# A change to a kernel

A Trainium2 kernel in Tile. Each change is traced through the code before it is run; then its result is given, and at the end why.

## The inputs

From the reference program:

~~~python
D_MODEL = 1024
BATCH = 1
SEQ = 512
DEPTH = 2
CTX_LEN = 256
GRID_W = 64
SSD_D_INNER = 2 * D_MODEL
SSD_HEADDIM = 64
SSD_HEADS = SSD_D_INNER // SSD_HEADDIM
SSD_GROUPS = 8
SSD_HPG = SSD_HEADS // SSD_GROUPS
SSD_STATE = 128
SSD_CONV = 5
SSD_CHUNK = 128
SSD_GN = SSD_GROUPS * SSD_STATE
XBC_WIDTH = SSD_D_INNER + 2 * SSD_GN
POOL_WIDTH = D_MODEL
POOL_WINDOWS = (2, 4, 8, 16)
POOL_GROUP = POOL_WIDTH // len(POOL_WINDOWS)
FFN_HIDDEN = -(-(8 * D_MODEL) // (3 * 256)) * 256
IN_COLS = SSD_D_INNER + XBC_WIDTH + 2 * SSD_HEADS + POOL_WIDTH + 2 * D_MODEL
IN_SPLITS = (SSD_D_INNER,
             SSD_D_INNER + XBC_WIDTH,
             SSD_D_INNER + XBC_WIDTH + 2 * SSD_HEADS,
             SSD_D_INNER + XBC_WIDTH + 2 * SSD_HEADS + POOL_WIDTH)
EPS = 1e-6
kernel_name = "hybrid_ssd_pool_dit_block"
_drawn_inputs = setup_inputs
def setup_inputs(seed: int = 0) -> dict:
    key = jax.random.key(seed)
    ks = jax.random.split(key, 24)
    f32 = jnp.float32
    def nrm(k, shape, scale):
        return jax.random.normal(k, shape, f32) * scale
    H = SSD_HEADS
    dt0 = jnp.exp(jax.random.uniform(ks[10], (DEPTH, 2, H), f32, minval=math.log(1e-3), maxval=math.log(1e-1)))
    return {
        "x": nrm(ks[0], (BATCH, SEQ, D_MODEL), 1.0),
        "c": nrm(ks[1], (BATCH, D_MODEL), 1.0),
        "ctx": nrm(ks[2], (BATCH, CTX_LEN, D_MODEL), 1.0),
        "c_ctx": nrm(ks[3], (D_MODEL,), 1.0),
        "w_ada": nrm(ks[4], (DEPTH, D_MODEL, 6 * D_MODEL), 0.5 * D_MODEL ** -0.5),
        "b_ada": nrm(ks[5], (DEPTH, 6 * D_MODEL), 0.02),
        "g_mix": 1.0 + nrm(ks[6], (DEPTH, D_MODEL), 0.05),
        "w_in": nrm(ks[7], (DEPTH, D_MODEL, IN_COLS), D_MODEL ** -0.5),
        "conv_w": nrm(ks[8], (DEPTH, SSD_CONV, XBC_WIDTH), SSD_CONV ** -0.5),
        "conv_b": nrm(ks[9], (DEPTH, XBC_WIDTH), 0.02),
        "dt_bias": dt0 + jnp.log(-jnp.expm1(-dt0)),
        "a_log": jnp.log(jax.random.uniform(ks[11], (DEPTH, 2, H), f32, minval=1.0, maxval=16.0)),
        "d_skip": 1.0 + nrm(ks[12], (DEPTH, 2, H), 0.05),
        "ssd_norm_w": 1.0 + nrm(ks[13], (DEPTH, SSD_D_INNER), 0.05),
        "w_ssd_out": nrm(ks[14], (DEPTH, SSD_D_INNER, D_MODEL), SSD_D_INNER ** -0.5),
        "pool_w": nrm(ks[15], (DEPTH, len(POOL_WINDOWS), POOL_GROUP, POOL_GROUP), POOL_GROUP ** -0.5),
        "pool_scale": 1.0 + nrm(ks[16], (DEPTH, POOL_WIDTH), 0.1),
        "w_pool_out": nrm(ks[17], (DEPTH, POOL_WIDTH, D_MODEL), POOL_WIDTH ** -0.5),
        "w_out": nrm(ks[18], (DEPTH, D_MODEL, D_MODEL), D_MODEL ** -0.5),
        "g_ffn": 1.0 + nrm(ks[19], (DEPTH, D_MODEL), 0.05),
        "w_gate_up": nrm(ks[20], (DEPTH, D_MODEL, 2 * FFN_HIDDEN), D_MODEL ** -0.5),
        "w_down": nrm(ks[21], (DEPTH, FFN_HIDDEN, D_MODEL), FFN_HIDDEN ** -0.5),
        "g_final": 1.0 + nrm(ks[22], (D_MODEL,), 0.05),
    }
def setup_inputs(seed=0):
    import zlib
    import numpy as np
    out = dict(_drawn_inputs(seed))
    spreads = {}
    factors = {'ctx': 8.0,
     'c_ctx': 6.357,
     'g_mix': 2.716,
     'conv_b': 8.0,
     'd_skip': 8.0,
     'ssd_norm_w': 4.934,
     'pool_scale': 2.696,
     'g_ffn': 2.734}
    for name, (base, spread) in spreads.items():
        noise = np.random.default_rng([zlib.crc32(name.encode()), seed]).standard_normal(out[name].shape)
        drawn = base * np.exp(spread * noise) if base else spread * noise
        out[name] = __import__('jax').numpy.asarray(drawn.astype(out[name].dtype))
    for name, factor in factors.items():
        out[name] = (out[name] * factor).astype(out[name].dtype)
    return out
~~~

## The kernel

This version passes the check below. Parts that the changes do not touch are left out, as marked.

~~~python
from contextlib import ExitStack
import numpy as np
import concourse.bass as bass
import concourse.tile as tile
from concourse import mybir
from concourse._compat import with_exitstack
F32 = mybir.dt.float32
F32R = mybir.dt.float32r
AF = mybir.ActivationFunctionType
ALU = mybir.AluOpType
PSUM = bass.MemoryType.PSUM
DRAM = bass.MemoryType.DRAM
P = 128
LAT, CTX = 512, 256
W = LAT + CTX
KT = 8
CO = 514
CW = CO + CTX
GROUPS = 8
EPS = 1e-6
HID = 2816
HT = HID // P
FPARTS = ((0, 8), (8, 8), (16, 6))
C_GMIX, C_GFFN, C_CW, C_CB, C_D0, C_D1 = 0, 8, 16, 176, 208, 224
C_SW, C_PS, C_BADA, C_DTB, C_ALOG, C_GFIN = 240, 256, 264, 312, 313, 377
NPK = 385
M_ID, M_LE, M_GE, M_GT, M_LT, M_ONE, M_MEAN, M_GMEAN = (i * P for i in range(8))
# ... lines 28 to 30 left out
SLOT = 2600.0
class _W:
    def __init__(self, k, src, n, lo):
        self.k, self.src, self.n, self.lo, self.t = k, src, n, lo, None
    def get(self):
        if self.t is None:
            self.t = self.k.load_w(self.src, self.n, self.lo)
        return self.t
class _K:
    def __init__(self, ctx, tc):
        self.tc, self.nc = tc, tc.nc
        self.uid = 0
        self.side, self.t = [], 0.0
        self.cst = ctx.enter_context(self.pool("cst", 1))
        self.wp = ctx.enter_context(self.pool("wp", 2))
        self.ps = ctx.enter_context(tc.tile_pool(name="ps", bufs=1, space=PSUM))
        self.dr = ctx.enter_context(tc.tile_pool(name="dr", bufs=1, space=DRAM))
    def pool(self, name, bufs, side="left"):
        return self.tc.tile_pool(name=name, bufs=bufs, side=side, reuse_waits="tile")
    def nm(self, s):
        self.uid += 1
        return f"{s}_{self.uid}"
    def tile(self, pool, tag, bufs, shape, dt=F32):
        return pool.tile(shape, dt, tag=tag, bufs=bufs, name=self.nm(tag))
    def psum(self, tag):
        return self.ps.tile([P, 512], F32, tag=tag, bufs={"pl": 2, "py": 2}.get(tag, 1), name=self.nm(tag))
    def dscr(self, name, shape):
        return self.dr.tile(shape, F32, tag=name, name=name)
    def load_w(self, src, n, lo_eng):
        nc = self.nc
        raw = self.tile(self.wp, "raw", 3, [P, 1024])
        nc.sync.dma_start(raw[:, :n], src)
        hi = self.tile(self.wp, "whi", 2, [P, 1024], F32R)
        lo = self.tile(self.wp, "wlo", 2, [P, 1024], F32R)
        nc.scalar.copy(hi[:, :n], raw[:, :n])
        e = nc.vector if lo_eng == "V" else nc.gpsimd
        e.tensor_tensor(lo[:, :n], raw[:, :n], hi[:, :n].bitcast(F32), op=ALU.subtract)
        return hi, lo
    def W(self, src, n=1024, lo="V"):
        return _W(self, src, n, lo)
    def tick(self):
        self.t = 0.0
        for g in list(self.side):
            if next(g, StopIteration) is StopIteration:
                self.side.remove(g)
    def drain(self):
        while self.side:
            self.tick()
    def mm3(self, o, w, off, act, c0, c1, first, last, m=P):
        T = self.nc.tensor
        hi, lo = w.get()
        wh, wl = hi[:, off:off + m], lo[:, off:off + m]
        ah, al = act
        T.matmul(o, wh, ah[:, c0:c1], start=first, stop=False)
        T.matmul(o, wl, ah[:, c0:c1], start=False, stop=False)
        T.matmul(o, wh, al[:, c0:c1], start=False, stop=last)
        self.t += 3 * (c1 - c0) / 2.37
        if self.t >= SLOT:
            self.tick()
    def run(self, items, nxt=None):
        for i, it in enumerate(items):
            it["w"].get()
            n = items[i + 1]["w"] if i + 1 < len(items) else nxt
            if n is not None:
                n.get()
            acts, m = it["acts"], it.get("m", P)
            offs = it.get("offs") or [k * m for k in range(len(acts))]
            for c0, c1 in it["rg"]:
                if c0 >= LAT:
                    o = self.psum("pc")[:m, :c1 - c0]
                else:
                    o = self.psum("pl")[:m, :c1 - c0]
                for k, a in enumerate(acts):
                    self.mm3(o, it["w"], offs[k], a, c0, c1, k == 0, k == len(acts) - 1, m)
                it["ev"](o, c0, c1)
FULL = ((0, LAT), (LAT, W))
LATR = ((0, LAT),)
CTXR = ((LAT, W),)
HALVES = (((0, 256),), ((256, 512),))
@with_exitstack
def tile_hybrid_ssd_pool_dit(ctx, tc, xin, cond, wada, pk, win, wdt, wso, wpw, wpo, wo, wgu, wdn,
                             masks, rcount, out):
    nc = tc.nc
    V, A, G, T = nc.vector, nc.scalar, nc.gpsimd, nc.tensor
    K = _K(ctx, tc)
    ctx.enter_context(tc.manual_schedule(engines={mybir.EngineType.PE}))
    cst = K.cst
    mk = cst.tile([P, 8 * P], F32, name="mk")
    nc.sync.dma_start(mk[:], masks)
    ident = mk[:, M_ID:M_ID + P]
    epst = cst.tile([P, 1], F32, name="epst")
    V.memset(epst[:], EPS)
    cnd = cst.tile([P, KT, 2], F32, name="cnd")
    nc.sync.dma_start(cnd[:], cond)
    scnd = cst.tile([P, KT, 32], F32, name="scnd")
# ... lines 126 to 128 left out
    for l in range(2):
        t = cst.tile([P, NPK], F32, name=f"pk{l}")
        nc.sync.dma_start(t[:], pk[l])
        pks.append(t)
        mods.append(cst.tile([P, 6, KT, 2], F32, name=f"mod{l}"))
        d = cst.tile([P, 16], F32, name=f"dsk{l}")
        G.tensor_tensor(d[:], t[:, C_D0:C_D0 + 16], t[:, C_D1:C_D1 + 16], op=ALU.add)
        dsk.append(d)
        a = cst.tile([P, 64], F32, name=f"aneg{l}")
# ... lines 138 to 141 left out
    def adaln_section(l, s, pool, bufs):
        acc = K.psum("py")[:, :256]
        for k in range(KT):
            for hf in range(2):
                w = K.tile(pool, "wada", bufs, [P, 512])
                c0 = s * 1024 + hf * 512
                nc.sync.dma_start(w[:], wada[l, k * P:(k + 1) * P, c0:c0 + 512])
                for q in range(2):
                    j = 2 * hf + q
                    T.matmul(acc[32 * j:32 * j + 32, :], scnd[:, k, :], w[:, q * 256:(q + 1) * 256],
                             start=k == 0, stop=k == KT - 1, tile_position=(0, 32 * j), skip_group_check=True)
                yield
        row = K.tile(pool, "adarow", 1, [P, 256])
        V.tensor_copy(row[:], acc)
        yield
        tp = K.psum("py")
        for h in range(2):
            T.transpose(tp[:, h * P:(h + 1) * P], row[:, h * P:(h + 1) * P], ident)
        m = mods[l][:, s]
        b = pks[l][:, C_BADA + s * KT:C_BADA + (s + 1) * KT]
        for h in range(2):
            V.tensor_tensor(m[:, h::2, :],
                            tp[:, h * P:(h + 1) * P].rearrange("p (j c) -> p j c", c=32)[:, :, 0:2],
                            b[:, h::2].unsqueeze(2).to_broadcast([P, 4, 2]), op=ALU.add)
        if s in scaled:
            g = pks[l][:, scaled[s]:scaled[s] + KT].unsqueeze(2).to_broadcast([P, KT, 2])
            V.scalar_tensor_tensor(m, m, 1.0, g, op0=ALU.add, op1=ALU.mult)
        yield
    def adaln(secs, pool, bufs):
        for l, s in secs:
            yield from adaln_section(l, s, pool, bufs)
    class Rms:
        def __init__(self, pool, c0, c1):
            self.pool, self.c0, self.c1, self.acc = pool, c0, c1, None
        def add(self, t):
            c0, c1 = self.c0, self.c1
            q = K.tile(self.pool, "tmp", 4, [P, W])
            A.activation(q[:, c0:c1], t[:, c0:c1], AF.Square)
            if self.acc is None:
                self.acc = q
            else:
                G.tensor_tensor(self.acc[:, c0:c1], self.acc[:, c0:c1], q[:, c0:c1], op=ALU.add)
        def fin(self, mask):
            c0, c1 = self.c0, self.c1
            r = K.tile(self.pool, "tmp", 4, [P, W])
            for a in range(c0, c1, 512):
                b = min(c1, a + 512)
                o = K.psum("pcb")[:, :b - a]
                T.matmul(o, mk[:, mask:mask + P], self.acc[:, a:b], start=True, stop=True)
                A.activation(r[:, a:b], o, AF.Ln, bias=epst[:])
            A.activation(r[:, c0:c1], r[:, c0:c1], AF.Exp, scale=-0.5)
            return r
    def norm_apply(rms, xt, acts, l, s, j):
        c0, c1 = rms.c0, rms.c1
        r = rms.fin(M_MEAN)
        for k in range(KT):
            t = K.tile(rms.pool, "tmp", 4, [P, W])
            hi, lo = acts[k]
            sh = mods[l][:, s, k, j:j + 1]
            V.scalar_tensor_tensor(t[:, c0:c1], xt[k][:, c0:c1], mods[l][:, s + 1, k, j:j + 1], r[:, c0:c1],
                                   op0=ALU.mult, op1=ALU.mult)
            A.activation(hi[:, c0:c1], t[:, c0:c1], AF.Identity, bias=sh)
            V.scalar_tensor_tensor(lo[:, c0:c1], t[:, c0:c1], sh, hi[:, c0:c1].bitcast(F32),
                                   op0=ALU.add, op1=ALU.subtract)
    def norm_gen(rms, *a):
        yield
        norm_apply(rms, *a)
    def pairs(pool, n=KT):
        return [(K.tile(pool, "h", 16, [P, W], F32R), K.tile(pool, "h", 16, [P, W], F32R)) for _ in range(n)]
    def split(t, hi, lo, n):
        A.copy(hi[:, :n], t[:, :n])
        V.tensor_tensor(lo[:, :n], t[:, :n], hi[:, :n].bitcast(F32), op=ALU.subtract)
    def pool_path(l, acts, cx, dp, first, nxt):
        n = W if cx else LAT
        rg = FULL if cx else LATR
        mdram, D = [], {}
        with K.pool(f"pp{l}", 2) as pp:
            if cx:
                K.side.append(adaln([(0, 2), (0, 4), (0, 3), (0, 5)], pp, 3))
            us = []
            for i in range(2):
                u = pp.tile([P, 912], F32, tag="pu", name=K.nm("pu"))
# ... lines 224 to 230 left out
            def u_item(i):
                gi = i // 2
                u, ul = us[i % 2]
                def ev(o, c0, c1):
                    if c0 == 0:
                        A.copy(ul[:, :, 8:72], o.rearrange("p (r w) -> p r w", w=64))
                    else:
                        A.copy(u[:, 648:904], o)
                    if c1 == n:
                        fin()
                def fin():
                    if gi not in rcs:
                        rcs[gi] = K.tile(pp, "rc", 2, [P, W])
                        nc.sync.dma_start(rcs[gi][:, :n], rcount[gi:gi + 1, :n].to_broadcast([P, n]))
                    rc = rcs[gi]
                    s = K.tile(pp, "sw", 2, [P, 912])
                    e = 912 if cx else 640
                    V.tensor_tensor(s[:, :e - 1], u[:, :e - 1], u[:, 1:e], op=ALU.add)
                    ln = e - 1
                    for st in range(1, gi + 1):
                        sh = 1 << st
                        ln -= sh
                        G.tensor_tensor(s[:, :ln], s[:, :ln], s[:, sh:sh + ln], op=ALU.add)
                    pm = K.tile(pp, "pm", 2, [P, W])
                    o = 8 - (1 << gi)
                    r3 = lambda t: t[:, :LAT].rearrange("p (r w) -> p r w", w=64)
                    V.tensor_tensor(r3(pm), s[:, :640].rearrange("p (r w) -> p r w", w=80)[:, :, o:o + 64], r3(rc),
                                    op=ALU.mult)
                    V.tensor_tensor(r3(pm), r3(pm), ul[:, :, 8:72], op=ALU.subtract)
                    if cx:
                        V.tensor_tensor(pm[:, LAT:], s[:, 640 + o:640 + o + CTX], rc[:, LAT:], op=ALU.mult)
                        V.tensor_tensor(pm[:, LAT:], pm[:, LAT:], u[:, 648:904], op=ALU.subtract)
                    pms[i] = (K.tile(pp, "pq", 20, [P, W], F32R), K.tile(pp, "pq", 20, [P, W], F32R))
                    split(pm, *pms[i], n)
                return dict(w=first if i == 0 and first else K.W(win[l, 48 + i]), acts=acts, rg=rg, ev=ev)
            pww = {}
            def pw_item(gi, ct):
# ... lines 268 to 272 left out
                def ev(o, c0, c1):
                    if c0 == 0:
                        qs[qi] = (K.tile(pp, "pq", 20, [P, W], F32R), K.tile(pp, "pq", 20, [P, W], F32R),
                                  K.tile(pp, "pm", 2, [P, W]))
                    hi, lo, t = qs[qi]
                    A.activation(t[:, c0:c1], o, AF.Copy, scale=pks[l][:, C_PS + qi:C_PS + qi + 1])
                    if c1 == n:
                        split(t, hi, lo, n)
                return dict(w=pww[r], acts=[pms[2 * gi], pms[2 * gi + 1]], offs=[base, base + P], rg=rg, ev=ev)
            def gp_item(c):
                def ev(o, c0, c1):
                    if c0 == 0:
                        ths[c] = K.tile(pp, "th", 3, [P, W])
                    A.activation(ths[c][:, c0:c1], o, AF.Tanh, scale=0.5)
                return dict(w=K.W(win[l, 64 + c]), acts=acts, rg=rg, ev=ev)
            def po_item(c):
                def ev(o, c0, c1):
                    th = ths[c]
                    V.scalar_tensor_tensor(th[:, c0:c1], th[:, c0:c1], 1.0, o, op0=ALU.add, op1=ALU.mult)
                    if c1 == n:
                        d = K.dscr(f"m{c}", [P, W])
                        nc.sync.dma_start(d[:, :n], th[:, :n])
                        mdram.append(d)
                return dict(w=K.W(wpo[l, c]), acts=[qs[k][:2] for k in range(KT)], rg=rg, ev=ev)
            def dt_item():
                def ev(o, c0, c1):
                    if c0 == 0:
                        D["tp"] = tc.tile_pool(name=f"dtmp{l}", bufs=1, reuse_waits="tile")
                        D["tpp"] = D["tp"].__enter__()
                        D["raw"] = D["tpp"].tile([64, W], F32, name=K.nm("dtraw"))
                    A.activation(D["raw"][:, c0:c1], o, AF.Identity, bias=pks[l][:64, C_DTB:C_DTB + 1])
                return dict(w=K.W(wdt[l], 512), acts=acts, m=64, rg=FULL, ev=ev)
# ... lines 305 to 319 left out
    def dt_gen(l, D, dp):
        tp = D["tpp"]
        raw = D["raw"]
# ... lines 323 to 326 left out
        v = tp.tile([P, 384], F32, name=K.nm("dtv"))
        V.tensor_copy(v[:], t[:, :384])
        e = tp.tile([P, 384], F32, name=K.nm("dte"))
# ... lines 330 to 332 left out
        q = tp.tile([P, 384], F32, name=K.nm("dtq"))
# ... lines 334 to 336 left out
        dt = dp.tile([P, 6, 64], F32, name=K.nm("dt"))
        V.scalar_tensor_tensor(dt[:].rearrange("p a b -> p (a b)"), v[:], 0.0, q[:], op0=ALU.max, op1=ALU.add)
        da = tp.tile([P, 2, 6, 32], F32, name=K.nm("da"))
# ... lines 340 to 343 left out
        for _ in range(5):
# ... lines 345 to 349 left out
        aj = dp.tile([P, 6, 64], F32, name=K.nm("aj"))
# ... lines 351 to 354 left out
        dec = dp.tile([P, 2, 6, 32], F32, name=K.nm("dec"))
# ... lines 356 to 359 left out
        wend = dp.tile([P, 6, 64], F32, name=K.nm("wend"))
# ... lines 361 to 367 left out
        ar = tp.tile([64, W], F32, name=K.nm("ar"))
# ... lines 369 to 374 left out
        V.tensor_copy(ar[:, LAT:], t2[:64, :CTX])
        A.activation(er[:], ar[:], AF.Exp)
        nc.sync.dma_start(arow[:].rearrange("c r t -> r c t"), ar[:].rearrange("r (c t) -> r c t", t=P))
        nc.sync.dma_start(erow[:], er[:])
        D.update(dt=dt, aj=aj, dec=dec, wend=wend, arow=arow, erow=erow)
    def ssd_gen(l, g, cvs, z, D, pool, yndram):
        full = l == 0
        n = W if full else LAT
        x, B, C = (cvs["x0"], cvs["x1"]), cvs["B"], cvs["C"]
        h0 = 4 * g
        off = lambda c: P * c if c < 4 else CO + P * (c - 4)
        tok, cs, wts, dst = {}, {}, {}, {}
        order = (4, 5, 0, 1, 2, 3)
        eorder = order if full else order[2:]
        y = []
        bank = {}
        dirs = {3: (1,), 0: (0,)}
        def s1(c):
            o = off(c)
            tr = K.psum("ptr")
            for i, s in enumerate((x[0], x[1], B)):
                T.transpose(tr[:, i * P:(i + 1) * P], s[:, o:o + P], ident)
            tk = K.tile(pool, "tok", 6, [P, 384])
            A.copy(tk[:], tr[:, :384])
            tok[c] = tk
            xw = K.tile(pool, "xw", 2, [P, 2, 4, 64])
            ds = dirs.get(c, (0, 1))
            d0, nd = ds[0], len(ds)
            G.tensor_tensor(xw[:, d0:d0 + nd],
                            tk[:, :256].rearrange("p (h q) -> p h q", h=4).unsqueeze(1).to_broadcast([P, nd, 4, 64]),
                            D["wend"][:, c, :].rearrange("p (d h) -> p d h", d=2)[:, d0:d0 + nd, h0:h0 + 4]
                            .unsqueeze(3).to_broadcast([P, nd, 4, 64]), op=ALU.mult)
            cs[c] = xw
        def step(d, dst_, src, c):
            t = K.tile(pool, "sct", 2, [P, 256])
            G.tensor_tensor(t[:].rearrange("p (h q) -> p h q", h=4),
                            cs[src][:, d, :].rearrange("p (h q) -> p h q", h=4),
                            D["dec"][:, d, c, h0:h0 + 4].unsqueeze(2).to_broadcast([P, 4, 64]), op=ALU.mult)
            V.tensor_tensor(cs[dst_][:, d, :], cs[dst_][:, d, :], t[:], op=ALU.add)
        def s2(c):
            ds = dirs.get(c, (0, 1))
            c0, c1 = ds[0] * 256, (ds[-1] + 1) * 256
            xw = cs[c]
            st = K.psum("pst")
            T.matmul(st[:, c0:c1], tok[c][:, 256:384], xw[:].rearrange("p d h q -> p (d h q)")[:, c0:c1],
                     start=True, stop=True)
            s_ = K.tile(pool, "cs", 6, [P, 2, 256])
            A.copy(s_[:].rearrange("p d q -> p (d q)")[:, c0:c1], st[:, c0:c1])
            cs[c] = s_
            if c == 5:
                step(0, 5, 4, 5)
                step(1, 4, 5, 4)
            elif c in (0, 1, 2):
                step(0, c, 5 if c == 0 else c - 1, c)
            elif c == 3:
                for b in (3, 2, 1):
                    step(1, b, 4 if b == 3 else b + 1, b)
        def cb(c):
            o = off(c)
            ab = K.tile(pool, "ab", 3, [P, 2, 4, P])
            for d in range(2):
                r0 = d * 32 + h0
                nc.sync.dma_start(ab[:, d], D["arow"][c:c + 1, r0:r0 + 4, :].to_broadcast([P, 4, P]))
            ajv = D["aj"][:, c, :].rearrange("p (d h) -> p d h", d=2)[:, :, h0:h0 + 4]
            G.tensor_tensor(ab[:], ab[:], ajv.unsqueeze(3).to_broadcast([P, 2, 4, P]), op=ALU.subtract)
            abf = ab[:].rearrange("p d h i -> p d (h i)")
            V.tensor_tensor(abf[:, 0], abf[:, 0], abf[:, 1], op=ALU.min)
            A.activation(abf[:, 0], abf[:, 0], AF.Exp)
            tr = K.psum("pcb")
            T.matmul(tr[:, :P], B[:, o:o + P], C[:, o:o + P], start=True, stop=True)
            cm = K.tile(pool, "cbm", 2, [P, 2, P])
            V.tensor_tensor(cm[:], tr[:, :P].unsqueeze(1).to_broadcast([P, 2, P]),
                            mk[:, M_LE:M_LE + 2 * P].rearrange("p (a b) -> p a b", a=2), op=ALU.mult)
            wt = K.tile(pool, "wt", 3, [P, 4, P])
            for h in range(4):
                A.activation(wt[:, h], cm[:, 0], AF.Copy, scale=D["dt"][:, c, h0 + h:h0 + h + 1])
            for h in range(4):
                V.scalar_tensor_tensor(wt[:, h], cm[:, 1], D["dt"][:, c, 32 + h0 + h:33 + h0 + h],
                                       wt[:, h], op0=ALU.mult, op1=ALU.add)
            V.tensor_tensor(wt[:], wt[:], ab[:, 0], op=ALU.mult)
            wts[c] = wt
        def intra(c):
            if c == 4:
                bank["c"] = K.psum("py")
            if c == 0:
                bank[0], bank[1] = K.psum("py"), K.psum("py")
            for pr in range(2):
                o = (bank[pr][:, c * P:(c + 1) * P] if c < 4 else
                     bank["c"][:, pr * 256 + (c - 4) * P:pr * 256 + (c - 3) * P])
                for q in range(2):
                    h = 2 * pr + q
                    T.matmul(o[q * 64:(q + 1) * 64, :], tok[c][:, h * 64:(h + 1) * 64],
                             wts[c][:, h], start=True, stop=True, tile_position=(0, 64 * q), skip_group_check=True)
            if c in (3, 5):
                for pr in range(2):
                    if len(y) < 2:
                        y.append(K.tile(pool, "y", 2, [P, W]))
# ... lines 472 to 479 left out
        def inter(pr, d):
            ea = K.tile(pool, "ea", 2, [P, W])
            for q in range(2):
                r = d * 32 + h0 + 2 * pr + q
                nc.sync.dma_start(ea[q * 64:(q + 1) * 64, :n], D["erow"][r:r + 1, :n].to_broadcast([64, n]))
            yb = K.psum("py")
            for c in range(4):
                T.matmul(yb[:, c * P:(c + 1) * P], cs[sin[d][c]][:, d, pr * P:(pr + 1) * P],
                         C[:, c * P:(c + 1) * P], start=True, stop=True)
            V.tensor_tensor(ea[:, :LAT], ea[:, :LAT], yb[:], op=ALU.mult)
            G.tensor_tensor(y[pr][:, :LAT], y[pr][:, :LAT], ea[:, :LAT], op=ALU.add)
            if full:
                c = 5 if d == 0 else 4
                yb = K.psum("pcb")
                T.matmul(yb[:, :P], cs[sin[d][c]][:, d, pr * P:(pr + 1) * P],
                         C[:, off(c):off(c) + P], start=True, stop=True)
                V.tensor_tensor(ea[:, c * P:(c + 1) * P], ea[:, c * P:(c + 1) * P], yb[:, :P], op=ALU.mult)
                G.tensor_tensor(y[pr][:, c * P:(c + 1) * P], y[pr][:, c * P:(c + 1) * P],
                                ea[:, c * P:(c + 1) * P], op=ALU.add)
        lag = 3
        nE = len(eorder)
        sh = 0 if full else 2
        for t in range(3 + sh + nE + lag):
            if t < 6:
                s1(order[t])
            if 2 <= t < 8:
                s2(order[t - 2])
            i = t - 2 - sh
            if 0 <= i < nE:
                cb(eorder[i])
            i -= lag
            if 0 <= i < nE:
                intra(eorder[i])
            yield
        for pr in range(2):
            for d in range(2):
                inter(pr, d)
                yield
        rms = Rms(pool, 0, n)
        for pr in range(2):
            V.tensor_tensor(y[pr][:, :n], y[pr][:, :n], z[pr][:, :n], op=ALU.mult)
            rms.add(y[pr])
        yield
        yield
        r = rms.fin(M_GMEAN)
        for pr in range(2):
            i = 2 * g + pr
            V.scalar_tensor_tensor(y[pr][:, :n], y[pr][:, :n], pks[l][:, C_SW + i:C_SW + i + 1], r[:, :n],
                                   op0=ALU.mult, op1=ALU.mult)
            hi, lo = K.tile(pool, "yr", 2, [P, W], F32R), K.tile(pool, "yr", 2, [P, W], F32R)
            split(y[pr], hi, lo, n)
            dh, dl = K.dscr(f"ynh{i}", [P, W]), K.dscr(f"ynl{i}", [P, W])
            nc.sync.dma_start(dh[:, :n], hi[:, :n].bitcast(F32))
            nc.sync.dma_start(dl[:, :n], lo[:, :n].bitcast(F32))
            yndram.append((dh, dl))
    def final_gen(rms, xt):
        yield
        r = rms.fin(M_MEAN)
        c0, c1 = rms.c0, rms.c1
        for k in range(KT):
            V.scalar_tensor_tensor(xt[k][:, c0:c1], xt[k][:, c0:c1], pks[1][:, C_GFIN + k:C_GFIN + k + 1],
                                   r[:, c0:c1], op0=ALU.mult, op1=ALU.mult)
            nc.sync.dma_start(out[k * P:(k + 1) * P, c0:c1], xt[k][:, c0:c1])
    xd = [K.dscr(f"xs{k}", [P, W]) for k in range(KT)]
    def x_tiles(pool):
        return [K.tile(pool, "x", 8, [P, W]) for _ in range(KT)]
    hpool = K.pool("h0", 16, "right")
    hp = hpool.__enter__()
    h1 = pairs(hp)
    with K.pool("s0", 2) as sp:
        ada = adaln([(0, 1), (0, 0)], sp, 16)
        for _ in ada:
            pass
        xt = x_tiles(sp)
        rl, rc_ = Rms(sp, 0, LAT), Rms(sp, LAT, W)
        for k in range(KT):
            nc.sync.dma_start(xt[k][:], xin[k * P:(k + 1) * P, :])
        for k in range(KT):
            rl.add(xt[k])
        norm_apply(rl, xt, h1, 0, 0, 0)
        for k in range(KT):
            rc_.add(xt[k])
        norm_apply(rc_, xt, h1, 0, 0, 1)
    first = None
    for l in range(2):
        cx = l == 0
        n = W if cx else LAT
        rg = FULL if cx else LATR
        with K.pool(f"dp{l}", 1) as dp:
            w0 = K.W(win[l, 16 + 16])
            mdram, D = pool_path(l, h1, cx, dp, first, w0)
            gdram, yndram = [], []
            with K.pool(f"sd{l}", 2) as sd:
                ups = []
                for i in range(2):
                    u = sd.tile([P, 774], F32, tag="up", bufs=2, name=K.nm("up"))
                    for c0 in (0, 514, 772):
                        G.memset(u[:, c0:c0 + 2], 0.0)
                    ups.append(u)
                cnt = [0]
                def conv_item(ci, key, out_, w=None, lo="V"):
                    r = FULL if (cx or key != "C") else LATR
                    def ev(o, c0, c1):
                        if c0 == 0:
                            out_["u"] = ups[cnt[0] % 2]
                            cnt[0] += 1
                        u = out_["u"]
                        A.copy(u[:, 2:514] if c0 == 0 else u[:, 516:772], o)
                        if c1 != r[-1][1]:
                            return
                        e = CW if len(r) == 2 else LAT
                        t = K.tile(sd, "cv", 7, [P, CW])
                        cw = lambda i: pks[l][:, C_CW + i * 32 + ci:C_CW + i * 32 + ci + 1]
                        G.tensor_scalar(t[:, :e], u[:, 2:2 + e], cw(2), pks[l][:, C_CB + ci:C_CB + ci + 1],
                                        op0=ALU.mult, op1=ALU.add)
                        for i in (0, 1, 3, 4):
                            V.scalar_tensor_tensor(t[:, :e], u[:, i:i + e], cw(i), t[:, :e],
                                                   op0=ALU.mult, op1=ALU.add)
                        A.activation(t[:, :e], t[:, :e], AF.Silu)
                        out_[key] = t
                    return dict(w=w or K.W(win[l, 16 + ci], lo=lo), acts=h1, rg=r, ev=ev)
                def z_item(ci, zs):
                    def ev(o, c0, c1):
                        if c0 == 0:
                            zs.append(K.tile(sd, "z", 2, [P, W]))
                        A.activation(zs[-1][:, c0:c1], o, AF.Silu)
                    return dict(w=K.W(win[l, ci], lo="G"), acts=h1, rg=rg, ev=ev)
                def gate_item(c):
                    st = {}
                    def ev(o, c0, c1):
                        if c0 == 0:
                            st["t"] = K.tile(sd, "tmp", 4, [P, W])
                        A.activation(st["t"][:, c0:c1], o, AF.Tanh, scale=0.5)
                        if c1 == n:
                            d = K.dscr(f"g{c}", [P, W])
                            nc.sync.dma_start(d[:, :n], st["t"][:, :n])
                            gdram.append(d)
                    return dict(w=K.W(win[l, 56 + c]), acts=h1, rg=rg, ev=ev)
                def a_items(g, o, w=None):
                    return [conv_item(16 + g, "B", o, w), conv_item(2 * g, "x0", o, lo="G"),
                            conv_item(2 * g + 1, "x1", o), conv_item(24 + g, "C", o, lo="G")]
                cur = {}
                its = [a_items(0, cur, w0)]
                outs = [cur]
                zs = [[] for _ in range(GROUPS)]
                for g in range(GROUPS):
                    o = {}
                    outs.append(o)
                    its.append((a_items(g + 1, o) if g + 1 < GROUPS else []) +
                               [z_item(2 * g + i, zs[g]) for i in range(2)] +
                               ([gate_item(c) for c in range(KT)] if g + 1 == GROUPS else []))
                wn = K.W(wso[l, 0, 0])
                for j, it in enumerate(its):
                    if j > 0:
                        K.side.append(ssd_gen(l, j - 1, outs[j - 1], zs[j - 1], D, sd, yndram))
                    K.run(it, its[j + 1][0]["w"] if j + 1 < len(its) else wn)
                K.drain()
        qpool = K.pool(f"q{l}", 16, "left" if l == 0 else "right")
        qp = qpool.__enter__()
        with K.pool(f"ff{l}", 2) as sp:
            def loadyn(pool, i0):
                r = pairs(pool)
                for c0, c1 in rg:
                    for i in range(8):
                        for j in range(2):
                            nc.sync.dma_start(r[i][j][:, c0:c1].bitcast(F32), yndram[i0 + i][j][:, c0:c1])
                return r
# ... lines 647 to 649 left out
            def so0_item(c, w=None):
                def ev(o, c0, c1):
                    if c0 == 0:
                        p1[c] = K.tile(sp, "x", 8, [P, W])
                    A.copy(p1[c][:, c0:c1], o)
                return dict(w=w or K.W(wso[l, c, 0]), acts=yn0, rg=rg, ev=ev)
            merged = []
            def so1_item(c):
                def ev(o, c0, c1):
                    V.tensor_tensor(p1[c][:, c0:c1], p1[c][:, c0:c1], o, op=ALU.add)
                    if c1 < n:
                        return
                    th = K.tile(sp, "th", 2, [P, W])
                    nc.sync.dma_start(th[:, :n], gdram[c][:, :n])
                    m = K.tile(sp, "mt", 2, [P, W])
                    nc.sync.dma_start(m[:, :n], mdram[c][:, :n])
                    V.scalar_tensor_tensor(th[:, :n], th[:, :n], 1.0, p1[c][:, :n], op0=ALU.add, op1=ALU.mult)
                    G.tensor_tensor(th[:, :n], th[:, :n], m[:, :n], op=ALU.add)
                    hi, lo = pairs(hp, 1)[0]
                    A.activation(hi[:, :n], th[:, :n], AF.Copy, scale=0.5)
                    V.scalar_tensor_tensor(lo[:, :n], th[:, :n], 0.5, hi[:, :n].bitcast(F32),
                                           op0=ALU.mult, op1=ALU.subtract)
                    merged.append((hi, lo))
                return dict(w=K.W(wso[l, c, 1]), acts=yn1, rg=rg, ev=ev)
            xt = []
            def resid(c, s, o, c0, c1):
                j = 0 if c0 < LAT else 1
                V.scalar_tensor_tensor(xt[c][:, c0:c1], o, mods[l][:, s, c, j:j + 1], xt[c][:, c0:c1],
                                       op0=ALU.mult, op1=ALU.add)
            def wo_item(c, r, rms, w=None):
                def ev(o, c0, c1):
                    resid(c, 2, o, c0, c1)
                    rms.add(xt[c])
                return dict(w=w or K.W(wo[l, c]), acts=merged, rg=r, ev=ev)
            splits = (LATR, CTXR) if cx else HALVES
            nw = K.W(wo[l, 0])
            K.run([so0_item(c, wn if c == 0 else None) for c in range(KT)] + [so1_item(c) for c in range(KT)], nw)
            for k in range(KT):
                xt.append(K.tile(sp, "x", 8, [P, W]))
                nc.sync.dma_start(xt[k][:, :n], xin[k * P:(k + 1) * P, :n] if l == 0 else xd[k][:, :n])
            h2 = pairs(qp)
            rmss = [Rms(sp, *r[0]) for r in splits]
            gw0 = K.W(wgu[l, 0])
            for i, r in enumerate(splits):
                nw2 = K.W(wo[l, 0]) if i == 0 else gw0
                K.run([wo_item(c, r, rmss[i], nw if c == 0 else None) for c in range(KT)], nw2)
                nw = nw2
                K.side.append(norm_gen(rmss[i], xt, h2, l, 3, 0 if r[0][0] < LAT else 1))
            if l == 0:
                K.side.append(adaln([(1, s) for s in (1, 0, 2, 4, 3, 5)], sp, 3))
            gus, act = {}, {}
            def gu_items(i, r, w=None):
                def ev_a(o, c0, c1):
                    if c0 == r[0][0]:
                        gus[i] = K.tile(sp, "th", 2, [P, W])
                    A.activation(gus[i][:, c0:c1], o, AF.Silu)
                def ev_b(o, c0, c1):
                    sa = gus[i]
                    if i not in act:
                        act[i] = pairs(hp, 1)[0]
                    hi, lo = act[i]
                    V.tensor_tensor(sa[:, c0:c1], sa[:, c0:c1], o, op=ALU.mult)
                    if c1 == r[-1][1]:
                        a, b = r[0][0], c1
                        A.copy(hi[:, a:b], sa[:, a:b])
                        V.tensor_tensor(lo[:, a:b], sa[:, a:b], hi[:, a:b].bitcast(F32), op=ALU.subtract)
                return [dict(w=w or K.W(wgu[l, i]), acts=h2, rg=r, ev=ev_a),
                        dict(w=K.W(wgu[l, HT + i]), acts=h2, rg=r, ev=ev_b)]
            def dn_item(p, c, r, rms):
                f0, fn = FPARTS[p]
                def ev(o, c0, c1):
                    resid(c, 5, o, c0, c1)
                    if rms:
                        rms.add(xt[c])
                return dict(w=K.W(wdn[l, c, :, f0 * P:(f0 + fn) * P], fn * P),
                            acts=[act[k] for k in range(f0, f0 + fn)], rg=r, ev=ev)
            for p, (f0, fn) in enumerate(FPARTS):
                its = []
                i0 = f0
                if p == 0:
                    for j, r in enumerate(splits):
                        for i in range(2):
                            its += gu_items(i, r, gw0 if i == 0 and j == 0 else None)
                    i0 = 2
                for i in range(i0, f0 + fn):
                    its += gu_items(i, rg)
                K.run(its)
                if p < 2:
                    K.run([dn_item(p, c, rg, None) for c in range(KT)])
                else:
                    rmss = [Rms(sp, *r[0]) for r in splits]
                    if l == 0:
                        h1 = pairs(qp)
                        first = K.W(win[1, 48])
                    for i, r in enumerate(splits):
                        K.run([dn_item(p, c, r, rmss[i]) for c in range(KT)], first if l == 0 and i == 1 else None)
                        if l == 0:
                            K.side.append(norm_gen(rmss[i], xt, h1, 1, 0, i))
                        else:
                            K.side.append(final_gen(rmss[i], xt))
                        if i == 0 and l == 0:
                            for k in range(KT):
                                nc.sync.dma_start(xd[k][:, :LAT], xt[k][:, :LAT])
                    K.drain()
        hpool.__exit__(None, None, None)
        hpool, hp = qpool, qp
    hpool.__exit__(None, None, None)
_ORDER = ["xin", "cond", "wada", "pk", "win", "wdt", "wso", "wpw", "wpo", "wo", "wgu", "wdn", "masks", "rcount"]
def _tiles(w):
    k, n = w.shape
    return np.ascontiguousarray(w.reshape(k // P, P, n // P, P).transpose(2, 1, 0, 3).reshape(n // P, P, k))
def _pc(v):
    return v.reshape(-1, P).T
def _pack(i):
# ... lines 764 to 774 left out
        for d, c0 in enumerate((C_D0, C_D1)):
# ... lines 776 to 790 left out
    f["wo"] = np.stack([_tiles(i["w_out"][l]) for l in range(2)])
    f["wgu"] = np.stack([_tiles(i["w_gate_up"][l]) for l in range(2)])
    f["wdn"] = np.stack([_tiles(i["w_down"][l]) for l in range(2)])
# ... lines 794 to 798 left out
    for gi, kk in enumerate((2, 4, 8, 16)):
        for c0, reps, ln in ((0, 8, 64), (LAT, 1, CTX)):
            t = np.arange(ln)
            cnt = np.clip(t + kk // 2, 0, ln) - np.clip(t - kk // 2, 0, ln)
            rc[gi, c0:c0 + reps * ln] = np.tile(1.0 / cnt, reps)
    f["rcount"] = rc
    return {k: np.ascontiguousarray(v) for k, v in f.items()}
def kernel(**inputs):
# ... lines 807 to 811 left out
    for name in _ORDER:
        a = packed[name]
        arrays[f"in_{name}"] = a
        args.append(nc.dram_tensor(f"in_{name}", a.shape, mybir.dt.from_np(a.dtype), kind="ExternalInput").ap())
    args.append(nc.dram_tensor("out_0", (1024, LAT), F32, kind="ExternalOutput").ap())
# ... lines 817 to 822 left out
~~~

## The check

Each version is built for the chip and then run in the instruction-level simulator with its race detector on. The run must end, and the outputs must be finite and agree with the reference within bounds. A version can fail by a data race, a semaphore race, a deadlock, NaN or inf, wrong values, a read of memory that it has not written, or a refusal by the build. The simulator fills memory that was never written with NaN and refuses most reads of bytes that still belong to an earlier tile. Tile gives a tile its slot at its first write; tiles of one tag take their slots in the order in which the code first writes them, while other ready work may be reordered; a deadlock over slots is found when the kernel is built. The race detector takes semaphore waits and drains, with what follows from them, as order. Queue order serves between TensorE's matmuls and transposes, except in the row-tile case below; on another engine it does not order a compute instruction's write after an earlier compute instruction's read, whatever the distance. It also counts as data races, when nothing orders them, two engines on one PSUM bank and 32-partition quadrant, reads included; two matmuls from different row tiles of one tiling mode into one bank and quadrant; and two Pool instructions in which different Q7 cores both read or both write the same 16 partitions, the cores being counted from each operand's start partition. A wait on an engine's compute instruction covers its earlier compute instructions. Most reads of SBUF or PSUM bytes last written under another tensor's name are refused, padding included.

## Change 1, to the kernel above

~~~diff
--- before.py
+++ after.py
@@ -62,9 +62,10 @@
         nc.sync.dma_start(raw[:, :n], src)
         hi = self.tile(self.wp, "whi", 2, [P, 1024], F32R)
         lo = self.tile(self.wp, "wlo", 2, [P, 1024], F32R)
-        nc.scalar.copy(hi[:, :n], raw[:, :n])
-        e = nc.vector if lo_eng == "V" else nc.gpsimd
-        e.tensor_tensor(lo[:, :n], raw[:, :n], hi[:, :n].bitcast(F32), op=ALU.subtract)
+        with self.tc.high_priority():
+            nc.scalar.copy(hi[:, :n], raw[:, :n])
+            e = nc.vector if lo_eng == "V" else nc.gpsimd
+            e.tensor_tensor(lo[:, :n], raw[:, :n], hi[:, :n].bitcast(F32), op=ALU.subtract)
         return hi, lo
     def W(self, src, n=1024, lo="V"):
         return _W(self, src, n, lo)
@@ -171,8 +172,9 @@
         for l, s in secs:
             yield from adaln_section(l, s, pool, bufs)
     class Rms:
-        def __init__(self, pool, c0, c1):
-            self.pool, self.c0, self.c1, self.acc = pool, c0, c1, None
+        def __init__(self, pool, c0, c1, eng=V):
+            self.pool, self.c0, self.c1, self.acc, self.eng = pool, c0, c1, None, eng
+            self.r = None
         def add(self, t):
             c0, c1 = self.c0, self.c1
             q = K.tile(self.pool, "tmp", 4, [P, W])
@@ -180,20 +182,27 @@
             if self.acc is None:
                 self.acc = q
             else:
-                G.tensor_tensor(self.acc[:, c0:c1], self.acc[:, c0:c1], q[:, c0:c1], op=ALU.add)
-        def fin(self, mask):
+                self.eng.tensor_tensor(self.acc[:, c0:c1], self.acc[:, c0:c1], q[:, c0:c1], op=ALU.add)
+        def fin(self, mask, early=False):
             c0, c1 = self.c0, self.c1
             r = K.tile(self.pool, "tmp", 4, [P, W])
+            self.r = r
             for a in range(c0, c1, 512):
                 b = min(c1, a + 512)
                 o = K.psum("pcb")[:, :b - a]
                 T.matmul(o, mk[:, mask:mask + P], self.acc[:, a:b], start=True, stop=True)
-                A.activation(r[:, a:b], o, AF.Ln, bias=epst[:])
-            A.activation(r[:, c0:c1], r[:, c0:c1], AF.Exp, scale=-0.5)
-            return r
+                ld = A.preload_act_table_set("natural_log_exp_and_others")
+                pass
+                if True:
+                    A.activation(r[:, a:b], o, AF.Ln, bias=epst[:])
+                A.activation(r[:, a:b], r[:, a:b], AF.Exp, scale=-0.5)
+                yield
     def norm_apply(rms, xt, acts, l, s, j):
         c0, c1 = rms.c0, rms.c1
-        r = rms.fin(M_MEAN)
+        if rms.r is None:
+            for _ in rms.fin(M_MEAN):
+                pass
+        r = rms.r
         for k in range(KT):
             t = K.tile(rms.pool, "tmp", 4, [P, W])
             hi, lo = acts[k]
@@ -394,8 +403,12 @@
             tr = K.psum("ptr")
             for i, s in enumerate((x[0], x[1], B)):
                 T.transpose(tr[:, i * P:(i + 1) * P], s[:, o:o + P], ident)
-            tk = K.tile(pool, "tok", 6, [P, 384])
-            A.copy(tk[:], tr[:, :384])
+            f = full or c < 4
+            if f:
+                T.matmul(tr[:, 384:512], B[:, o:o + P], C[:, o:o + P], start=True, stop=True)
+            e = 512 if f else 384
+            tk = K.tile(pool, "tok", 6, [P, 512])
+            A.copy(tk[:, :e], tr[:, :e])
             tok[c] = tk
             xw = K.tile(pool, "xw", 2, [P, 2, 4, 64])
             ds = dirs.get(c, (0, 1))
@@ -430,7 +443,6 @@
                 for b in (3, 2, 1):
                     step(1, b, 4 if b == 3 else b + 1, b)
         def cb(c):
-            o = off(c)
             ab = K.tile(pool, "ab", 3, [P, 2, 4, P])
             for d in range(2):
                 r0 = d * 32 + h0
@@ -440,10 +452,8 @@
             abf = ab[:].rearrange("p d h i -> p d (h i)")
             V.tensor_tensor(abf[:, 0], abf[:, 0], abf[:, 1], op=ALU.min)
             A.activation(abf[:, 0], abf[:, 0], AF.Exp)
-            tr = K.psum("pcb")
-            T.matmul(tr[:, :P], B[:, o:o + P], C[:, o:o + P], start=True, stop=True)
             cm = K.tile(pool, "cbm", 2, [P, 2, P])
-            V.tensor_tensor(cm[:], tr[:, :P].unsqueeze(1).to_broadcast([P, 2, P]),
+            G.tensor_tensor(cm[:], tok[c][:, 384:512].unsqueeze(1).to_broadcast([P, 2, P]),
                             mk[:, M_LE:M_LE + 2 * P].rearrange("p (a b) -> p a b", a=2), op=ALU.mult)
             wt = K.tile(pool, "wt", 3, [P, 4, P])
             for h in range(4):
@@ -499,12 +509,12 @@
         lag = 3
         nE = len(eorder)
         sh = 0 if full else 2
-        for t in range(3 + sh + nE + lag):
+        for t in range(max(8, 1 + sh + nE + lag)):
             if t < 6:
                 s1(order[t])
             if 2 <= t < 8:
                 s2(order[t - 2])
-            i = t - 2 - sh
+            i = t - 1 - sh
             if 0 <= i < nE:
                 cb(eorder[i])
             i -= lag
@@ -515,13 +525,14 @@
             for d in range(2):
                 inter(pr, d)
                 yield
-        rms = Rms(pool, 0, n)
+        rms = Rms(pool, 0, n, G)
         for pr in range(2):
             V.tensor_tensor(y[pr][:, :n], y[pr][:, :n], z[pr][:, :n], op=ALU.mult)
             rms.add(y[pr])
         yield
         yield
-        r = rms.fin(M_GMEAN)
+        yield from rms.fin(M_GMEAN)
+        r = rms.r
         for pr in range(2):
             i = 2 * g + pr
             V.scalar_tensor_tensor(y[pr][:, :n], y[pr][:, :n], pks[l][:, C_SW + i:C_SW + i + 1], r[:, :n],
@@ -534,7 +545,9 @@
             yndram.append((dh, dl))
     def final_gen(rms, xt):
         yield
-        r = rms.fin(M_MEAN)
+        for _ in rms.fin(M_MEAN):
+            pass
+        r = rms.r
         c0, c1 = rms.c0, rms.c1
         for k in range(KT):
             V.scalar_tensor_tensor(xt[k][:, c0:c1], xt[k][:, c0:c1], pks[1][:, C_GFIN + k:C_GFIN + k + 1],
@@ -547,18 +560,19 @@
     hp = hpool.__enter__()
     h1 = pairs(hp)
     with K.pool("s0", 2) as sp:
-        ada = adaln([(0, 1), (0, 0)], sp, 16)
-        for _ in ada:
-            pass
         xt = x_tiles(sp)
         rl, rc_ = Rms(sp, 0, LAT), Rms(sp, LAT, W)
         for k in range(KT):
             nc.sync.dma_start(xt[k][:], xin[k * P:(k + 1) * P, :])
-        for k in range(KT):
-            rl.add(xt[k])
+        for r_ in (rl, rc_):
+            for k in range(KT):
+                r_.add(xt[k])
+        for r_ in (rl, rc_):
+            for _ in r_.fin(M_MEAN):
+                pass
+        for _ in adaln([(0, 1), (0, 0)], sp, 16):
+            pass
         norm_apply(rl, xt, h1, 0, 0, 0)
-        for k in range(KT):
-            rc_.add(xt[k])
         norm_apply(rc_, xt, h1, 0, 0, 1)
     first = None
     for l in range(2):
@@ -616,8 +630,8 @@
                             gdram.append(d)
                     return dict(w=K.W(win[l, 56 + c]), acts=h1, rg=rg, ev=ev)
                 def a_items(g, o, w=None):
-                    return [conv_item(16 + g, "B", o, w), conv_item(2 * g, "x0", o, lo="G"),
-                            conv_item(2 * g + 1, "x1", o), conv_item(24 + g, "C", o, lo="G")]
+                    return [conv_item(16 + g, "B", o, w), conv_item(24 + g, "C", o, lo="G"),
+                            conv_item(2 * g, "x0", o), conv_item(2 * g + 1, "x1", o, lo="G")]
                 cur = {}
                 its = [a_items(0, cur, w0)]
                 outs = [cur]
@@ -680,7 +694,7 @@
                 def ev(o, c0, c1):
                     resid(c, 2, o, c0, c1)
                     rms.add(xt[c])
-                return dict(w=w or K.W(wo[l, c]), acts=merged, rg=r, ev=ev)
+                return dict(w=w or K.W(wo[l, c], lo="V" if r is splits[0] else "G"), acts=merged, rg=r, ev=ev)
             splits = (LATR, CTXR) if cx else HALVES
             nw = K.W(wo[l, 0])
             K.run([so0_item(c, wn if c == 0 else None) for c in range(KT)] + [so1_item(c) for c in range(KT)], nw)
@@ -689,16 +703,16 @@
                 nc.sync.dma_start(xt[k][:, :n], xin[k * P:(k + 1) * P, :n] if l == 0 else xd[k][:, :n])
             h2 = pairs(qp)
             rmss = [Rms(sp, *r[0]) for r in splits]
-            gw0 = K.W(wgu[l, 0])
+            gw0 = K.W(wgu[l, 0], lo="G")
             for i, r in enumerate(splits):
-                nw2 = K.W(wo[l, 0]) if i == 0 else gw0
+                nw2 = K.W(wo[l, 0], lo="G") if i == 0 else gw0
                 K.run([wo_item(c, r, rmss[i], nw if c == 0 else None) for c in range(KT)], nw2)
                 nw = nw2
                 K.side.append(norm_gen(rmss[i], xt, h2, l, 3, 0 if r[0][0] < LAT else 1))
             if l == 0:
                 K.side.append(adaln([(1, s) for s in (1, 0, 2, 4, 3, 5)], sp, 3))
             gus, act = {}, {}
-            def gu_items(i, r, w=None):
+            def gu_items(i, r, w=None, lo="V"):
                 def ev_a(o, c0, c1):
                     if c0 == r[0][0]:
                         gus[i] = K.tile(sp, "th", 2, [P, W])
@@ -713,15 +727,15 @@
                         a, b = r[0][0], c1
                         A.copy(hi[:, a:b], sa[:, a:b])
                         V.tensor_tensor(lo[:, a:b], sa[:, a:b], hi[:, a:b].bitcast(F32), op=ALU.subtract)
-                return [dict(w=w or K.W(wgu[l, i]), acts=h2, rg=r, ev=ev_a),
-                        dict(w=K.W(wgu[l, HT + i]), acts=h2, rg=r, ev=ev_b)]
+                return [dict(w=w or K.W(wgu[l, i], lo=lo), acts=h2, rg=r, ev=ev_a),
+                        dict(w=K.W(wgu[l, HT + i], lo=lo), acts=h2, rg=r, ev=ev_b)]
             def dn_item(p, c, r, rms):
                 f0, fn = FPARTS[p]
                 def ev(o, c0, c1):
                     resid(c, 5, o, c0, c1)
                     if rms:
                         rms.add(xt[c])
-                return dict(w=K.W(wdn[l, c, :, f0 * P:(f0 + fn) * P], fn * P),
+                return dict(w=K.W(wdn[l, c, :, f0 * P:(f0 + fn) * P], fn * P, "G" if r is splits[1] else "V"),
                             acts=[act[k] for k in range(f0, f0 + fn)], rg=r, ev=ev)
             for p, (f0, fn) in enumerate(FPARTS):
                 its = []
@@ -729,7 +743,7 @@
                 if p == 0:
                     for j, r in enumerate(splits):
                         for i in range(2):
-                            its += gu_items(i, r, gw0 if i == 0 and j == 0 else None)
+                            its += gu_items(i, r, gw0 if i == 0 and j == 0 else None, "G")
                     i0 = 2
                 for i in range(i0, f0 + fn):
                     its += gu_items(i, rg)
~~~

### Trace

1. The diff, hunk by hunk.
 - `load_w`: the hi copy and lo subtract go under `high_priority()`. Tags `raw`, `whi`, `wlo` are unchanged.
 - `Rms`: new `eng` (default V) and `self.r`. `fin` becomes a generator that preloads an activation table set, takes Exp per 512-column piece and yields after each piece.
 - `norm_apply`: runs `fin` only if `rms.r` is None.
 - `s1`: adds a matmul of B and C into `tr[:, 384:512]` (tag `ptr`). `tok` grows from 384 to 512 columns, 6 slots.
 - `cb`: loses its `pcb` matmul. `cm` is now made by G from `tok[c][:, 384:512]`.
 - Step loop: `range(max(8, 1 + sh + nE + lag))`, with `cb` one step earlier.
 - `ssd_gen` tail: `Rms(..., G)` and `yield from rms.fin`.
 - `final_gen`: exhausts `fin`.
 - Start-up: both Rms sums and both `fin` calls precede `adaln`.
 - `a_items`: order B, C, x0, x1.
 - The lo engine changes for several weights.

2. `load_w`. Does priority reorder first writes within a tag? `raw` is written by the DMA outside the block; `hi` and `lo` keep code order within their tags, and each has one writer. The subtract reads `raw` and `hi`, whose writes precede it. G reads only SBUF here. It closes.

3. `fin` in the start-up pool, tag `tmp`, 4 slots. `rl`: acc takes one slot, the q tiles rotate, then `rc_` adds its acc. Live tiles are two accs, and each `fin` adds one r. After `rl.fin`, `rl.acc` has had its last read, so its slot frees; after `rc_.fin` likewise. The two r tiles leave two slots for the `t` tiles of `norm_apply`. No cycle. Each bound `r[:, a:b]` is written by Ln before Exp reads it; for (512, 768) the loop makes one piece.

4. `s1`, PSUM. `tr` is one bank of 512 fp32. Three transposes fill 0:384, then the matmul with start=True writes 384:512. Does its start destroy the transposes? The Trainium skill's PSUM page states that `first_mm` clears bits and not data over the bank, and nothing here accumulates afterwards. The copy reads `:e` with e = 512 only when the matmul ran. For l = 1, c = 4 and 5 have f False, and `eorder` leaves those out of `cb`, so columns 384:512 are never read there. C is LAT-only in that layer, and `off(c)` for c < 4 stays below 512. Sound.

5. `cb` and G. `cm` reads SBUF `tok` and `mk`, both legal for Pool. `cb(eorder[i])` runs at t = i + 1 + sh. For l = 0, `s1(order[i])` ran at t = i. For l = 1, i = 0 gives c = 0 at t = 3, and `s1(0)` ran at t = 2. The tile exists in each case. `tok` slots: six chunks, six slots, and intra for a chunk is three steps after its `cb`. No excess within a group.

6. Loop length. l = 0: max(8, 10) = 10 steps, where the old count was 12. `intra` runs at t = 4..9, so all six chunks finish. For l = 1: max(8, 10) = 10, with `cb` at t = 3..6 and `intra` at t = 6..9. `s2(3)` is at t = 7 and precedes `inter`. The chunk work is complete.

7. What does the shorter loop move? Next calls 1..10 run the loop, 11..14 run the four `inter` calls, and call 15 runs `V.tensor_tensor(y[pr][:, :n], y[pr][:, :n], z[pr][:, :n], ...)`. Before it was call 17. `z` is the list `zs[j - 1]`, filled by `z_item` inside the same `K.run(its[j])` that ticks this generator: `zs.append(...)` in the ev at c0 == 0, and columns 512:768 only in the ev at c0 == 512. Does call 15 come after both evs of the second z item?

8. Ticks for l = 0. One CTX mm3 adds 3·256/2.37 = 324.05, one LAT mm3 adds 648.1. Eight units of 324.05 are 2592.4, below SLOT = 2600, so a tick needs 9 units, or 10 if a LAT mm3 steps over from 8. An item is 8 LAT mm3 (2 units each), then 8 CTX mm3 (1 each). Carry after an item, with its ticks:
 - 0 → 5 (2), 5 → 1 (3), 1 → 7 (2), 7 → 3 (3)
 - 3 → 8 (2), 8 → 3 (3)
 - 2 → 7 (2), 4 → 8 (2), 6 → 1 (3)
 The four items of `its[0]` therefore end at 3 or 8 from any start, and six items return to the same value. Each full run of six items gives 15 ticks.

9. Run 1 with carry 3. Items B, C, x0, x1, z0 tick 2, 3, 2, 3, 2, total 12. z1 starts at carry 8: tick 13 after its first LAT mm3, tick 14 after five more, two LAT mm3 leave 4, the LAT ev runs and appends `z[1]`, then five CTX mm3 give 9 and tick 15. Three CTX mm3 remain, so the ev for 512:768 has not run. Call 15 reads `z[1][:, :768]` when only 0:512 were written. The write of 512:768 comes later in program order, so no dependency can make this read wait for it. The old call 17 fell after the run's 15 ticks, when both evs were done.

10. Carry 8 instead: ticks 3, 2, 3, 2, 3 total 13; z1 starts at carry 3, and tick 15 falls in its eighth LAT mm3, before the ev, so `z[1]` does not exist and the build stops on an index error. Which carry holds depends on the end of `pool_path`, in left-out lines. A drain that ticks sets `self.t` to 0, and 0 → 5 → 1 → 7 → 3 gives carry 3.

11. The bytes in question: tag `z` has two slots in pool `sd`. For group 0, columns 512:768 of the second slot were written by nobody under that name; a later group meets the previous group's z tile there. A read of either is refused.

12. The remaining places. Layer 1: three full items and three LAT items make 120 units, at most 14 ticks, so call 15 falls in the next run, after both z items. The `a_items` order keeps all four keys set before the generator starts. The lo engines G and V both read SBUF only. `final_gen` runs `fin` fully before its use of r.

13. Weighing: the early read of the second z tile follows from printed tick arithmetic in layer 0 and does not depend on scheduling. With carry 3 it is a read of unwritten columns; with carry 8 it is a build error. The former is the likelier, through the drain. The forecast is a read of memory not written or still another tile's.

Verdict before the run: it reads memory that it has not written, or goes out of bounds (chance of passing: 10 in 100).

### Result

The version read memory that it had not written, or went out of bounds.

~~~text
RuntimeError: Attempt to read data for sbuf tensor z_544_3466 (id: 433) accessed memory that's potentially conflicting with
  - th_364_2145 (line 54, id: 308)
~~~

## Trying a fix

Steps 9 and 11 found it: `z_544_3466` (id 433) is likely group 0's second z tile, whose unwritten columns 512:768 still belong to `th_364_2145` (id 308). The multiply must follow tick 15, so one `yield` moves before it.

~~~diff
--- before.py
+++ after.py
@@ -526,9 +526,9 @@
                 inter(pr, d)
                 yield
+        yield
         rms = Rms(pool, 0, n, G)
         for pr in range(2):
             V.tensor_tensor(y[pr][:, :n], y[pr][:, :n], z[pr][:, :n], op=ALU.mult)
             rms.add(y[pr])
-        yield
         yield
         yield from rms.fin(M_GMEAN)
~~~

The multiply becomes call 16. With carry 3 or 8, a six-item run gives exactly 15 ticks, so call 16 comes in the next run, after both z items. The generator still ends at call 19 in layer 0 and 18 in layer 1, before the next group's `y` tiles. No tile is added. The remaining risk is a second fault hidden behind this read, in the new `fin` or the left-out lines. Chance of passing: 86 in 100.

The patched version passed the check.

The passing run confirms the cause, though the patched version was not run on a chip. The patch cures the fault: the product is emitted one call later, after both z items. It gives up one of the two yields between the product and `fin`, so that no empty call lies between them; the ten-trip loop and the last call, 19 in layer 0 and 18 in layer 1, stay. The order still rests on the tick count, so another change of item sizes or `SLOT` would need a recount.

## Why change 1 failed

The rule is the check's refusal to read bytes that this tensor has not written. Tile can make a read wait only for writes emitted before it. Nothing in `ssd_gen` tested that z was whole: the old 12-trip loop put the product at call 17, beyond the run's ticks, and that count alone protected it. A chip would be harmed: stale bytes would multiply the context columns of y (not run).

The trace in hindsight. Steps 7 to 9 decided it, and they hold on a recount: the shift from call 17 to call 15, the 15 ticks of six full items, and the last tick after five CTX `mm3` calls of the second z item. The layer 1 bound of 14 ticks from 120 units in step 12 holds too.

Step 10 left the carry open, since it rests on left-out lines of `pool_path`. The result settles it: a refused read, not an index error, means that the second z existed, which fits carry 3. The patched version's pass shows no second fault.

To carry over. When a change shortens a generator that is stepped by a work counter, recount at which call it reads a tile filled by the very run that ticks it, and check that every column range of that tile has been emitted by then.
